# A change to a kernel

A Trainium2 kernel in raw Bass. Each change is traced through the code before it is run; then its result is given, and at the end why.

## The inputs

From the reference program:

~~~python
D_MODEL = 1024
BATCH = 1
SEQ = 256
DEPTH = 1
CHUNK = 64
N_META = 16
META_PAD = (CHUNK - N_META % CHUNK) % CHUNK
RMS_EPS = 1e-6
GLA_HEADS = 4
GLA_DK = D_MODEL // 8
GLA_DV = D_MODEL // 4
GLA_GATE_RANK = 16
GLA_GATE_NORM = 16.0
GLA_QK = GLA_HEADS * GLA_DK
GLA_VW = GLA_HEADS * GLA_DV
SSD_D_INNER = 2 * D_MODEL
SSD_HEADDIM = 64
SSD_HEADS = SSD_D_INNER // SSD_HEADDIM
SSD_GROUPS = 4
SSD_HPG = SSD_HEADS // SSD_GROUPS
SSD_STATE = 128
SSD_CONV = 4
SSD_BC = SSD_GROUPS * SSD_STATE
SSD_XBC = SSD_D_INNER + 2 * SSD_BC
PEER_HEADS = 8
PEER_N_KEYS = 128
PEER_N_EXPERTS = PEER_N_KEYS * PEER_N_KEYS
PEER_KEY_DIM = 256
PEER_HALF = PEER_KEY_DIM // 2
PEER_TOPK = 16
PEER_BLOCK = 256
IN_SPLITS = (GLA_QK, GLA_QK, GLA_VW, GLA_VW, GLA_GATE_RANK, SSD_D_INNER, SSD_XBC, SSD_HEADS, D_MODEL, D_MODEL)
IN_WIDTH = GLA_QK * 2 + GLA_VW * 2 + GLA_GATE_RANK + SSD_D_INNER + SSD_XBC + SSD_HEADS + 2 * D_MODEL
DEPTH_2 = 2
N_A_LAYERS = DEPTH_2 // 2
RET_HEADS = 4
def setup_inputs(seed=0):
    out = dict(first_inputs(seed))
    for name, value in second_inputs(seed + 1).items():
        if name != "x":
            out[name + "_2"] = value
    return out
def setup_inputs(seed=0):
    import zlib
    import numpy as np
    out = dict(_drawn_inputs(seed))
    spreads = {}
    factors = {'ret_norm_post_2': 3.301, 'kv_norm_2': 4.5, 'sb_norm_pre_2': 4.268, 'sb_norm_post_2': 4.96}
    for name, (base, spread) in spreads.items():
        noise = np.random.default_rng([zlib.crc32(name.encode()), seed]).standard_normal(out[name].shape)
        drawn = base * np.exp(spread * noise) if base else spread * noise
        out[name] = __import__('jax').numpy.asarray(drawn.astype(out[name].dtype))
    for name, factor in factors.items():
        out[name] = (out[name] * factor).astype(out[name].dtype)
    return out
~~~

## The kernel

This version passes the check below. Parts that the changes do not touch are left out, as marked.

~~~python
import math
from contextlib import ExitStack
import numpy as np
import concourse.bass as bass
from concourse import mybir
F32 = mybir.dt.float32
F32R = mybir.dt.float32r
U32 = mybir.dt.uint32
ALU = mybir.AluOpType
ACT = mybir.ActivationFunctionType
AX = mybir.AxisListType
D = 1024
NM = 16
TX = 256
T = NM + TX
NTOP = 16
EPS = 1e-6
CH = 1024
NR = 4
NS = 5
AHEAD = 4
XW = 8 * T + 8 * TX
ARENA = 27648
# ... lines 24 to 33 left out
C_ID, C_SCAN, C_AHEAD, C_IOTA = 0, 128, 128 + 4 * T, 384 + 4 * T
# ... lines 35 to 42 left out
    for which in GATES_XS:
# ... lines 44 to 60 left out
        ("N", "w_kv_2", 1024, 4, 1024), ("N", "sb_w_in_2", 1024, 4, 1024),
        ("N", "sb_w_out_2", 0, 2, 2048),
    ]
def chunk_plan():
    chunks = []
    for kind, name, c0, n, k in tile_order():
        width, rows = (128, 1024) if kind == "T" else (512, 256)
        group = 4 if kind == "T" and k > 1024 else 1
        chunks += [(kind, name, c0 + width * (g + i), kk, k) for g in range(0, n, group) for kk in range(k // rows)
                   for i in range(group)]
    return chunks
PEER_END = next(n for n, c in enumerate(chunk_plan()) if c[1] == "ret_w_in_2")
STREAMS = [("small", 1), ("k", 4), ("q", 4), ("v", 8), ("g", 8), ("bc", 8), ("gx", 32), ("ya", 8), ("z", 16), ("yb", 16), ("out", 8),
           ("pq", 16), ("vg0", 4), ("rope", 16), ("vg", 28), ("y1", 16), ("key", 8), ("query", 8), ("v2", 16), ("sg", 16), ("y2", 16)]
LAST = {name: sum(n for _, n in STREAMS[:i + 1]) - 1 for i, (name, _) in enumerate(STREAMS)}
# ... lines 76 to 81 stand in the diff
RING_AT = {i: n for n, i in enumerate(IN_RING)}
def last_of_pair(n):
    return PEER_END - 1 - (PEER_END - 1 - n) % NS
class Signal:
    def __init__(self, sem):
        self.sem, self.count, self.at = sem, 0, {}
    def up(self, *names):
        self.count += 1
        for name in names:
            self.at[name] = self.count
        return self.sem, 1
    def of(self, *names):
        return self.sem, max(self.at[name] for name in names)
    def now(self):
        return self.sem, self.count
class Counted(Signal):
    def of(self, *names):
        return self.sem, max(self.at.get(name, 1) for name in names)
# ... lines 100 to 104 left out
class Passed:
    def __init__(self, engine):
        self.engine, self.seen = engine, {}
    def wait_ge(self, sem, value):
        if self.seen.get(sem.name, 0) < value:
            self.seen[sem.name] = value
            self.engine.wait_ge(sem, value)
PAUSE = ("pause",)
class Strand:
    def __init__(self, steps):
        self.steps, self.over = steps, False
    def go(self):
        for step in self.steps:
            if step is PAUSE:
# ... lines 119 to 121 left out
def order_of_work():
    done = set()
    at = {"split": 0, "next": 0, "limit": PEER_END, "bank": 0, "steps": 1, "banks": (0, 1, 2, 3)}
    sides, mid, late, pending, mixed = [], [], [], [], []
    def say(*step):
        done.add(step)
        return step
# ... lines 129 to 425 left out
    def out(blk, tt, i, b):
        yield say("out_add", blk, tt, i, b)
        done.add(("h", blk, tt))
    def h_turned(blk):
        for k in range(4 * blk, 4 * blk + 4):
            yield say("h_turn", k)
    def first_half():
        while ("h", 0, 1) not in done:
            yield PAUSE
        yield PAUSE
        yield from h_turned(0)
        yield PAUSE
    side(first_half())
    yield from stream_N("out", 2, 8, out)
    yield from side_all()
# ... lines 441 to 446 stand in the diff
            yield say("top", n, part)
            if part < 4:
                yield PAUSE
    first_topk = Strand(topk(0))
    def first_scores():
        yield say("scores", 0, 1)
        yield from first_topk.go()
    def second_scores():
        yield say("scores", 1, 1)
        side(peer_side())
    def key_scores(f, n):
        yield say("scores", f, n)
    def pq(f, i, b):
        yield say("pq", f, i, b)
        if f < 2:
            mid.append(second_scores() if f else first_scores())
        elif f % 2 and f < 15:
            mid.append(key_scores(f - 1, 2))
    lent = {}
    for n, j in enumerate(SPARE_OF):
# ... lines 467 to 472 stand in the diff
            return all(("split", i) in done for i in lent.get(j, ())) and (j != 6 or ("rows_weighted",) in done)
        if j < TILES:
            return ("scores", 14, 2) in done
        if j < TILES + NS:
            return ("used", last_of_pair(j - TILES)) in done
# ... lines 478 to 487 stand in the diff
        for _ in range(2):
            yield from first_topk.go()
        ahead, n_ahead, m_next, waiting = first_topk, 0, 0, []
        def gathers(limit=256):
            nonlocal m_next
            while m_next < limit and (limit == 8 or ("top", m_next // 16, 3) in done):
                step = gather(m_next)
                if step is None:
                    return
                yield step
                m_next += 1
        def weighed():
            ms = waiting.pop(0)
            if len(ms) > 1 and ("weigh", *ms) not in done:
                yield say("weigh", *ms)
            for x in ms:
                yield ("sum", x, ms[0] if len(ms) > 1 else None)
# ... lines 505 to 511 stand in the diff
        group, quiet, tile, fenced = [], [], None, False
        for m in range(256):
            yield say("dot", m)
            group.append(m)
            if m >= LAST_WIDE + 2 and m % 2 == 0 and at["split"] < PEER_END + NR:
                if not fenced:
                    fenced = True
                    yield say("fence", max(x for x, j in slot_of.items() if TILES <= j < TILES + NS))
                    at["limit"] = len(KINDS)
                yield from split(at["split"])
            if m_next == 256 and ("hold",) not in done:
                yield say("hold")
            if ("scores", 14, 2) not in done:
                for ms in waiting:
# ... lines 526 to 550 left out
            if m == LAST_WIDE + 1:
                tile = Strand(first_tile(max(x for x, j in slot_of.items() if j >= TILES + NS)))
# ... lines 553 to 602 left out
        yield from squares(1, [second_values(c) for c in range(4)])
# ... lines 604 to 607 left out
    tile = Strand(last_tile(max(x for x, j in slot_of.items() if j >= TILES + NS)))
# ... lines 609 to 689 left out
    def key(f, i, b):
        yield say("key", f, i, b)
# ... lines 692 to 696 left out
    yield from stream_T("key", range(8), key)
# ... lines 698 to 777 left out
    yield from stream_N("y2", 2, 16, y2, ready=sb_ready, late=NS)
def build(nc, stream, par, rows, con1, con2, xin, xt, meta, subk, peer_uv, out):
    ctx = ExitStack()
    with ctx:
        def sb(name, shape, dt=F32):
            return ctx.enter_context(nc.sbuf_tensor(name, shape, dt))
        def sem(name):
            return ctx.enter_context(nc.semaphore(name))
        raw = [sb(f"raw{i}", [128, CH]) for i in range(NR)]
        SLAB = sb("SLAB", [128, 2 * NS * CH + 2 * XW])
        slab_at = nc.sbuf_base - 4 * (2 * NS * CH + 2 * XW)
        def in_slab(name, at, n):
            return nc.alloc_sbuf_tensor_at(name, [128, n], F32R, offset=slab_at + 4 * at)
        whi = [in_slab(f"whi{i}", 2 * CH * i, CH) for i in range(NS)]
        wlo = [in_slab(f"wlo{i}", 2 * CH * i + CH, CH) for i in range(NS)]
        XH = in_slab("XH", 2 * NS * CH, XW)
        XL = in_slab("XL", 2 * NS * CH + XW, XW)
        C1 = sb("C1", [128, NC1])
        PAR = sb("PAR", [128, NPAR])
        SM = sb("SM", [128, 512])
        AR = sb("AR", [128, ARENA])
# ... lines 799 to 804 left out
        def place(name, at, n):
            assert at + n <= ARENA, name
            return AR[:, at:at + n]
# ... lines 808 to 844 left out
        GA = place("GA", 7120, 2048).rearrange("p (f t) -> p f t", f=8)
        GB = place("GB", 9168, 2048).rearrange("p (f t) -> p f t", f=8)
        Y = place("Y", 11216, 4096).rearrange("p (i c) -> p i c", i=2)
        BN = place("BN", 15312, 1536).rearrange("p (i c) -> p i c", i=3)
        XD = place("XD", 16848, 1536).rearrange("p (i c) -> p i c", i=3)
        XE = place("XE", 18384, 1024).rearrange("p (i c) -> p i c", i=2)
        CBM = place("CBM", 19408, 512).rearrange("p (b i t) -> p b i t", b=2, i=2)
        M = place("M", 2768, 4096).rearrange("p (b i r t) -> p b i r t", b=2, i=2, r=8)
        SS = place("SS", 19920, 512)
        IN = place("IN", 20432, 512)
        ZS = place("ZS", 20944, 1024).rearrange("p (b c) -> p b c", b=2)
        DY = place("DY", 0, 512).rearrange("p (b i c) -> p b i c", b=2, i=2)
        H = place("H", 25600, 2048).rearrange("p (i d) -> p i d", i=2)
        MXH, MXL = ARR[:, 16848:16848 + 2048], ARR[:, 16848 + 2048:16848 + 4096]
        GW = place("GW", 2048, 1024)
        SUBK = place("SUBK", 6144, 2048)
        HN = place("HN", 0, 2048).rearrange("p (i d) -> p i d", i=2)
        QT = place("QT", 13824, 1024).rearrange("p (b f t) -> p b f t", b=2, f=2)
        S = [place(f"S{i}", 8192 + 2048 * i, 2048).rearrange("p (f k) -> p f k", f=16) for i in range(2)]
        TV = place("TV", 12288, 32).rearrange("p (s k) -> p s k", s=2)
        TI = place("TI", 12320, 32).rearrange("p (s k) -> p s k", s=2)
        TF = place("TF", 12352, 32).rearrange("p (s k) -> p s k", s=2)
        BV = place("BV", 12384, 16)
        BI = place("BI", 12400, 16)
        AB = place("AB", 12416, 32).rearrange("p (s k) -> p s k", s=2)
        AF = place("AF", 12448, 32).rearrange("p (s k) -> p s k", s=2)
        SEL = place("SEL", 12480, 32).rearrange("p (s k) -> p s k", s=2)
        CAND = place("CAND", 12512, 256)
        EQ = place("EQ", 12768, 512).rearrange("p (s k a) -> p s k a", s=2, k=16)
        DG = place("DG", 13280, 512).rearrange("p (b c) -> p b c", b=4)
        IDX, WT, AV, CC = (C1[:, C_SCAN + 256 * j:C_SCAN + 256 * j + 256].rearrange("p (i n) -> p i n", i=2) for j in range(4))
        IDX = IDX.bitcast(U32)
        slots = [place(f"UV{j}", at, 2048) for j, at in enumerate((4096, 14848, 16896, 18944, 20992, 23040, 2048))]
        high = 8 * T
        slots += [SLAB[:, 2 * NS * CH + XW * j + high:2 * NS * CH + XW * j + high + 2048] for j in range(2)]
# ... lines 880 to 891 stand in the diff
        CS = place("CS", 13824, 512)
        K2 = place("K2", 2048, NC2)
        DN = place("DN", 25088, 256).rearrange("p (i c) -> p i c", i=2)
        QR = place("QR", 4608, 4096).rearrange("p (f t) -> p f t", f=16)
        VN = place("VN", 8704, 4096).rearrange("p (i c) -> p i c", i=2)
        SGR = place("SGR", 12800, 4096).rearrange("p (i c) -> p i c", i=2)
        ON = place("ON", 16896, 4096).rearrange("p (i c) -> p i c", i=2)
        RX = place("RX", 20992, 1536).rearrange("p (j t) -> p j t", j=6)
        GR = place("GR", 23296, 1024)
        VNH = ARR[:, 8704:12800].rearrange("p (i c) -> p i c", i=2)
        VNL = [XH[:, 8 * TX:16 * TX], XL[:, 8 * TX:16 * TX]]
        SC = place("SC", 0, 384)
        SCH = ARR[:, 22528:23296].rearrange("p (b c) -> p b c", b=2)
        SCL = ARR[:, 24320:25088].rearrange("p (b c) -> p b c", b=2)
# ... lines 906 to 931 left out
            if which == "ret":
                return XH, XL, ret_at[f]
            return (XH, XL, TX * f) if f < 8 else (*wide_spare, TX * (f - 8))
        def pick_of(m):
            h, i = divmod(m // 16, 2)
            return i, 16 * h + m % 16
        def picks_of(ms):
            i, c = pick_of(ms[0])
            return i, slice(c, pick_of(ms[-1])[1] + 1)
        s_raw = [sem(f"tile_loaded{i}") for i in range(NR)]
        s_extra = {i: sem(f"tile_ahead{i}") for i in EXTRA}
        s_x0, s_x1, s_meta, s_con1, s_par, s_d, s_h = (sem(n) for n in ("x0_loaded", "x1_loaded", "meta_loaded", "con1_loaded", "par_loaded",
                                                                      "d_loaded", "h_loaded"))
        s_xt = [sem(f"features_loaded{j}") for j in range(2)]
# ... lines 946 to 952 stand in the diff
            return s_raw[RING_AT[i] % NR], 16 * (RING_AT[i] // NR + 1)
        def tensor_program(pe, hi, lo, prod, side, act, dve, pool):
            on = Passed(pe)
            free, slot_of, uses, summed = {}, {}, {}, {}
            pe_ssd = None
            def triple(o, sh, sl, mh, ml, first, last):
                pe.matmul(o, sh, mh, start=first, stop=False)
                pe.matmul(o, sh, ml, start=False, stop=False)
                return pe.matmul(o, sl, mh, start=False, stop=last)
            def bank(b):
                if free.get(b):
                    on.wait_ge(*free[b])
            def features(key, at, stride=TX, xh=XH, xl=XL):
                offset = at if isinstance(at, list) else [at + stride * k for k in range(16)]
                return lambda k, t0, n: (xh[:, offset[k] + t0:offset[k] + t0 + n], xl[:, offset[k] + t0:offset[k] + t0 + n], dve.of((key, k)))
# ... lines 968 to 971 left out
            moving = {"qkv": raw_x, "g": raw_x, "conv": x, "gx": x, "z": x, "ya": features("o_x", 8 * T), "yb": features("yT", y_at),
                      "out": features("mix", 0, TX, MXH, MXL), "pq": features("h_turn", 0), "rope": features("tile_turned1", 0),
                      "vg0": features("tile_turned0", 0), "vg": features("tile_turned1", 0), "y1": features("ret_x", ret_at), "key": features("xkv", 0),
# ... lines 975 to 985 left out
            for step, *at in order_of_work():
# ... lines 987 to 997 left out
                elif step == "T":
# ... lines 999 to 1034 left out
                    m = triple(ps[b][:, 0:n], whi[i % NS][:, ws], wlo[i % NS][:, ws], xh, xl, k == 0, last)
                    if ends:
                        m.then_inc(*prod.up((i, 1)))
                elif step == "N":
# ... lines 1039 to 1045 left out
                    m = triple(ps[b][:, :], xh, xl, whi[i % NS][:, ws], wlo[i % NS][:, ws], k == 0, last)
# ... lines 1047 to 1221 left out
                elif step == "out_add":
                    blk, tt, i, b = at
                    free[b] = dve.of(("out_add", blk, tt))
                elif step == "h_turn":
                    k, = at
                    b, f = k % 4 + 4 * (1 - k // 4), slice(128 * k, 128 * k + 128)
                    on.wait_ge(*dve.of(("out_add", k // 4, 1)))
                    bank(b)
                    pe.transpose(ps[b][:, 0:128], H[:, 0, f], ident)
                    pe.transpose(ps[b][:, 128:256], H[:, 1, f], ident).then_inc(*side.up(("h_turn", k)))
# ... lines 1232 to 1237 left out
                    h = f0 // 2
                    b = 6 + h % 2
                    on.wait_ge(s_subk, 16)
                    on.wait_ge(*act.of(("pq", f0 + n - 1)))
                    if f0 % 2 == 0:
                        bank(b)
                    for i in range(2):
                        for f in range(f0, f0 + n):
                            j = f % 2
                            m = pe.matmul(ps[b][:, 256 * i + 128 * j:256 * i + 128 * j + 128], QT[:, h % 2, j, 128 * i:128 * i + 128],
                                          SUBK[:, 128 * f:128 * f + 128], start=True, stop=True)
                    m.then_inc(*side.up(("scores", f0 + n - 1)))
                    if (f0 + n) % 2 == 0:
                        free[b] = act.of(("scores", f0 + n - 1))
# ... lines 1252 to 1262 stand in the diff
                    for half in range(2):
                        if c == 0:
                            bank(2 * i + half)
                        t = pe.matmul(ps[2 * i + half][:, :], d, rows_in[:, 512 * half:512 * half + 512], start=c == 0, stop=c == 127)
                        if half == 0 and m == 255:
                            t.then_inc(*side.up("sum_half"))
                    t.then_inc(*side.up(("sum", m), ("sums", i)))
                elif step == "tile_add":
                    i, half = at
                    free[2 * i + half] = dve.of(("tile_add", i, half))
                elif step == "tile_turn":
                    i, k, _ = at
                    b, f = TURNED[i][k], slice(128 * k, 128 * k + 128)
                    on.wait_ge(*dve.of(("tile_add", i, k // 4)))
                    if i or k < 4:
                        bank(b)
                    pe.transpose(ps[b][:, COLUMN[i][k]], H[:, i, f], ident).then_inc(*side.up((f"tile_turn{i}", k)))
# ... lines 1280 to 1327 left out
                elif step == "h_home":
# ... lines 1329 to 1331 left out
                    for i in range(2):
                        m = pe.matmul(ps[b][:, 128 * i:128 * i + 128], H[:, i, 128 * k:128 * k + 128], ident, start=i == 0, stop=False,
# ... lines 1334 to 1346 left out
                elif step == "key":
                    f, i, b = at
                    free[b] = act.of(("key", f))
# ... lines 1350 to 1396 left out
        def scalar_program(a, hi, lo, prod, side, act, dve, pool):
            on = Passed(a)
            slot_of, fence, exp_and_ln = {}, None, False
            def root(name, ss, at=464):
                on.wait_ge(*dve.of(("inverse", name)))
                a.activation(SM[0:ss.shape[0], at:at + ss.shape[1]], ss, ACT.Sqrt).then_inc(*act.up(("sqrt", name)))
            for step, *at in order_of_work():
# ... lines 1404 to 1412 left out
                elif step == "x_roots":
                    on.wait_ge(s_x0, 16)
                    on.wait_ge(*act.now())
                    a.activation(junk[:, 0, :], HX[:, 0, :], ACT.Square, accum_out=ss[:, 0:1]).then_inc(*act.up())
                    on.wait_ge(s_meta, 16)
                    on.wait_ge(*act.now())
                    a.activation(junk[0:16, 0, :], HX[0:16, 2, :], ACT.Square, accum_out=ss[0:16, 2:3]).then_inc(*act.up("x_squares"))
                    root("x", ss[:, 0:3])
# ... lines 1421 to 1427 left out
                elif step == "split":
# ... lines 1429 to 1433 left out
                    if i >= NS:
                        on.wait_ge(*prod.of((i - NS, 1)))
# ... lines 1436 to 1438 left out
                    a.activation(in_two(whi[i % NS][:, :]), src, ACT.Copy).then_inc(*hi.up(i))
# ... lines 1440 to 1509 left out
                elif step == "att_squares":
# ... lines 1511 to 1514 left out
                    for h in range(4):
# ... lines 1516 to 1518 left out
                        a.activation(oN[:, h * 256:h * 256 + 256], o, ACT.Square,
                                     accum_out=SM[:, 16 + h:17 + h]).then_inc(*act.up(("att_squares", i)))
                elif step == "att_norm":
                    root(("att", at[0]), SM[:, 16:20])
# ... lines 1523 to 1583 left out
                elif step == "z":
# ... lines 1585 to 1587 left out
                    a.activation(ZS[:, tt, :], Y[:, tt, 512 * blk:512 * blk + 512], ACT.Square,
                                 accum_out=SM[:, c:c + 1]).then_inc(*act.up(("z", blk, tt)))
                elif step == "y_root":
                    g, = at
                    root(("y", g), SM[:, 16 + 2 * g:(20 if g == 0 else 18 + 2 * g)])
                elif step == "yT":
                    f, = at
                    on.wait_ge(*side.of(("yT", f)))
                    on.wait_ge(*prod.of((LAST["z"] if f >= 8 else LAST["ya"], 1)))
                    a.activation(XH[:, y_at[f]:y_at[f] + TX], ps[4 + f % 4][:, 0:TX], ACT.Copy, scale=par_(P_SSDN + f)).then_inc(*act.up(("yT", f)))
                elif step == "mix":
                    f, = at
                    on.wait_ge(*dve.of(("yb", f)))
                    a.activation(MXH[:, TX * f:TX * f + TX], GA[:, f, :], ACT.Copy, scale=0.5).then_inc(*act.up(("mix", f)))
                elif step == "out_add":
                    blk, tt, i, b = at
                    if blk == 0:
                        on.wait_ge(*dve.of(("out_add", 0, tt)))
                        a.activation(HN[:, tt, 0:512], H[:, tt, 0:512], ACT.Square, accum_out=SM[:, 24 + tt:25 + tt]).then_inc(*act.up())
                elif step == "h_turn":
                    k, = at
                    on.wait_ge(*side.of(("h_turn", k)))
                    on.wait_ge(*prod.of((LAST["yb"], 1)))
                    a.activation(XH[:, TX * k:TX * k + TX], ps[k % 4 + 4 * (1 - k // 4)][:, 0:TX], ACT.Copy,
                                 scale=par_(P_FFN + k)).then_inc(*act.up(("h_turn", k)))
                elif step == "h_root":
                    for i in range(2):
                        on.wait_ge(*dve.of(("out_add", 1, i)))
                        a.activation(HN[:, i, 512:1024], H[:, i, 512:1024], ACT.Square,
                                     accum_out=SM[:, 26 + i:27 + i]).then_inc(*act.up("h_squares"))
                    root("h", SM[:, 24:26])
                elif step == "pq":
                    f, i, b = at
                    on.wait_ge(*prod.of((i, 1)))
                    if f >= 4:
                        on.wait_ge(*side.of(("scores", f // 2 * 2 - 3)))
                    a.copy(QT[:, f // 2 % 2, f % 2, :], ps[b][:, 0:TX]).then_inc(*act.up(("pq", f)))
                elif step == "scores":
                    f0, n = at
                    b, j0 = 6 + f0 // 2 % 2, f0 % 2
                    on.wait_ge(*side.of(("scores", f0 + n - 1)))
                    on.wait_ge(*dve.of(("root", "h")))
                    if f0 >= 8:
                        on.wait_ge(*lo.of(EXTRA[10 if f0 >= 12 else 7]))
                    for i in range(2):
                        a.activation(S[i][:, f0:f0 + n, :],
                                     ps[b][:, 256 * i + 128 * j0:256 * i + 128 * (j0 + n)].rearrange("p (f k) -> p f k", f=n),
                                     ACT.Copy, scale=SM[:, 24 + i:25 + i]).then_inc(*act.up(*[("scores", f) for f in range(f0, f0 + n)]))
                elif step == "top":
                    n, part = at
                    if part == 4:
                        h, i = divmod(n, 2)
                        on.wait_ge(*dve.of(("best", n)))
                        a.activation(WT[:, i, 16 * h:16 * h + 16], BV, ACT.Exp, bias=SM[:, 28:29],
                                     accum_out=SM[:, 29:30]).then_inc(*act.up(("weights", n)))
                elif step == "gelu":
                    i, c = picks_of(at)
                    on.wait_ge(*dve.of(("dot", at[-1])))
                    a.activation(CC[:, i, c], AV[:, i, c], ACT.Gelu_apprx_tanh, scale=SM[:, 24 + i:25 + i]).then_inc(*act.up(("gelu", at[0])))
                elif step == "sum":
                    m, group = at
                    if group is not None:
                        i, c = pick_of(m)
# ... lines 1651 to 1653 left out
                        a.activation(DG[:, m % 4, :], ident, ACT.Copy, scale=CC[:, i, c:c + 1]).then_inc(*act.up(("diagonal", m)))
# ... lines 1655 to 1661 left out
                elif step == "tile_square":
# ... lines 1663 to 1666 left out
                    a.activation(J, H[:, i, 512 * half:512 * half + 512], ACT.Square, accum_out=SM[:, c:c + 1]).then_inc(*act.up())
                elif step == "tile_square2":
# ... lines 1669 to 1672 left out
                    a.activation(J, HN[:, i, 512 * half:512 * half + 512], ACT.Square, accum_out=SM[:, c:c + 1]).then_inc(*act.up("tile_squares"))
                elif step == "mid_roots":
                    root("mid", SM[:, 16:20])
# ... lines 1676 to 1697 left out
                elif step == "ret_root":
                    root("ret", SM[:, 16:24])
# ... lines 1700 to 1721 left out
                elif step in ("y1", "y2"):
# ... lines 1723 to 1726 left out
                    a.activation(J2, ps[b][:, :], ACT.Square, accum_out=SM[:, c:c + 1]).then_inc(*act.up((step, blk, tt)))
                elif step == "ret_rms":
                    root("ret_y", SM[:, 24:26])
# ... lines 1730 to 1739 left out
                elif step == "ret_post":
                    for half in range(2):
                        for i in range(2):
# ... lines 1743 to 1745 left out
                            a.activation(J2, H[:, i, 512 * half:512 * half + 512], ACT.Square,
                                         accum_out=SM[:, c:c + 1]).then_inc(*act.up("h2_squares"))
                    root("h2", RH)
                elif step == "key":
                    f, i, b = at
                    on.wait_ge(*prod.of((i, 1)))
                    a.copy(KS[:, f, :], ps[b][:, 0:TX]).then_inc(*act.up(("key", f)))
# ... lines 1753 to 1788 left out
                elif step == "sb_root":
                    tt, = at
                    root(("sb_y", tt), SM[:, 24 + tt:25 + tt], 464 + tt)
        def vector_program(v, hi, lo, prod, side, act, dve, pool):
            on = Passed(v)
            slot_of, landed, uses = {}, {}, {}
            def root(name, sq, n, eps=EPS):
# ... lines 1796 to 1802 left out
            def newton(name, sq, w, y):
# ... lines 1804 to 1808 left out
                v.scalar_tensor_tensor(sq, sq, 1.5, y, ALU.add, ALU.mult).then_inc(*dve.up(("root", name)))
# ... lines 1810 to 1824 left out
            def pairs(name, i, h, c):
# ... lines 1826 to 1828 left out
                v.tensor_single_scalar(AB[:, 0, c].bitcast(U32), BI[:, c].bitcast(U32), 4, ALU.logical_shift_right).then_inc(*dve.up())
                v.tensor_single_scalar(AB[:, 1, c].bitcast(U32), BI[:, c].bitcast(U32), 15, ALU.bitwise_and).then_inc(*dve.up())
                on.wait_ge(*dve.now())
                v.tensor_copy(AF[:, :, c], AB[:, :, c].bitcast(U32)).then_inc(*dve.up())
# ... lines 1833 to 1840 left out
                v.scalar_tensor_tensor(IDX[:, i, 16 * h + c.start:16 * h + c.stop], SEL[:, 0, c], 128.0, SEL[:, 1, c],
                                       ALU.mult, ALU.add).then_inc(*dve.up(name))
            for step, *at in order_of_work():
# ... lines 1844 to 1852 left out
                elif step == "x_roots":
# ... lines 1854 to 1857 left out
                    root("x", ss[:, 0:3], D)
# ... lines 1859 to 1879 left out
                elif step == "split":
# ... lines 1881 to 1883 left out
                    v.tensor_tensor(in_two(wlo[i % NS][:, :]), src, in_two(whi[i % NS][:, :]).bitcast(F32), ALU.subtract).then_inc(*lo.up(i))
# ... lines 1885 to 1992 left out
                elif step == "att":
                    i, = at
                    part = ps[7][:, 0:256].rearrange("p (h t) -> p h t", h=4)
                    mask = C1[:, C_AHEAD:C_AHEAD + 256].bitcast(U32).rearrange("p (h t) -> p h t", h=4)
# ... lines 1997 to 1999 left out
                elif step == "att_norm":
                    i, = at
                    on.wait_ge(*act.of(("att_squares", i)))
                    root(("att", i), SM[:, 16:20], 256, SM[:, 400 + i:401 + i])
# ... lines 2004 to 2083 left out
                elif step == "y_root":
# ... lines 2085 to 2087 left out
                    root(("y", g), SM[:, 16 + 2 * g:18 + 2 * groups[-1]], 512)
# ... lines 2089 to 2111 left out
                elif step == "out_add":
                    blk, tt, i, b = at
                    h = H[:, tt, 512 * blk:512 * blk + 512]
                    on.wait_ge(*prod.of((i, tt)))
                    on.wait_ge(s_h, 16)
                    v.tensor_tensor(h, h, ps[b][:, :], ALU.add).then_inc(*dve.up(("out_add", blk, tt)))
# ... lines 2118 to 2123 left out
                elif step == "h_root":
                    on.wait_ge(*act.of("h_squares"))
                    v.tensor_tensor(SM[:, 24:26], SM[:, 24:26], SM[:, 26:28], ALU.add).then_inc(*dve.up())
                    root("h", SM[:, 24:26], D)
                elif step == "top":
                    n, part = at
                    h, i = divmod(n, 2)
                    idx, w = BI.bitcast(U32), WT[:, i, 16 * h:16 * h + 16]
                    if part < 2:
                        on.wait_ge(*act.of(("scores", 2 * h + part)))
                        v.engine_nop().then_inc(*dve.up())
                        best16(TV[:, part, :], TI[:, part, :].bitcast(U32), S[i][:, 2 * h + part, :])
                    elif part == 2:
                        on.wait_ge(*dve.now())
                        v.tensor_copy(TF, TI.bitcast(U32)).then_inc(*dve.up())
                        v.tensor_tensor(CAND.rearrange("p (a b) -> p a b", a=16), TV[:, 0, :].unsqueeze(2).broadcast_to([128, 16, 16]),
                                        TV[:, 1, :].unsqueeze(1).broadcast_to([128, 16, 16]), ALU.add).then_inc(*dve.up())
                        if n == 0:
# ... lines 2142 to 2145 left out
                            pairs("first_picks", i, h, slice(0, 8))
                        else:
                            on.wait_ge(*act.of(("weights", n - 1)))
                            best16(BV, idx, CAND)
                            on.wait_ge(*dve.now())
                            v.tensor_scalar(SM[:, 28:29], BV[:, 0:1], -1.0, None, ALU.mult).then_inc(*dve.up(("best", n)))
                    elif part == 3:
                        if n == 0:
                            v.match_replace(CAND, BV[:, 0:8], CAND, NEG).then_inc(*dve.up())
                            on.wait_ge(*dve.now())
                            v.max(BV[:, 8:16], CAND).then_inc(*dve.up())
                            on.wait_ge(*dve.now())
                            v.max_index(idx[:, 8:16], BV[:, 8:16], CAND).then_inc(*dve.up())
                            v.tensor_scalar(SM[:, 28:29], BV[:, 0:1], -1.0, None, ALU.mult).then_inc(*dve.up(("best", n)))
                        pairs(("picks", n), i, h, slice(8 if n == 0 else 0, 16))
                    else:
                        on.wait_ge(*act.of(("weights", n)))
# ... lines 2163 to 2181 stand in the diff
                    i, c = picks_of(at)
                    on.wait_ge(*act.of(("gelu", at[0])))
                    on.wait_ge(*dve.of(("weights", at[0] // 16)))
                    v.tensor_tensor(CC[:, i, c], CC[:, i, c], WT[:, i, c], ALU.mult).then_inc(*dve.up(("weigh", at[0])))
                elif step == "sum":
                    m, group = at
                    if group is None:
                        i, c = pick_of(m)
                        on.wait_ge(*act.of(("gelu", m)))
                        on.wait_ge(*side.of(("sum", m - 4)))
                        v.tensor_scalar(DG[:, m % 4, :], ident, CC[:, i, c:c + 1], WT[:, i, c:c + 1], ALU.mult, ALU.mult).then_inc(
                            *dve.up(("diagonal", m)))
                elif step == "tables_in":
                    v.tensor_tensor(SM[:, 32:40], par_(P_FIN, 8), par_(P_RPRE, 8), ALU.mult).then_inc(*dve.up("final_gain"))
                elif step == "tile_add":
                    i, half = at
                    h = H[:, i, 512 * half:512 * half + 512]
# ... lines 2199 to 2206 left out
                elif step == "tile_gain":
                    i, half = at
                    c = slice(512 * half, 512 * half + 512)
                    on.wait_ge(s_rows, GAINS["final"])
                    on.wait_ge(*dve.of(("tile_add", i, half)))
                    v.tensor_tensor(HN[:, i, c], H[:, i, c], gfin[:, c], ALU.mult).then_inc(*dve.up(("tile_gain", i, half)))
                elif step == "mid_roots":
# ... lines 2214 to 2226 left out
                    root("mid", SM[:, 16:20], None)
# ... lines 2228 to 2252 left out
                elif step == "h_final":
                    on.wait_ge(*dve.of("mid_roots"))
                    for i in range(2):
                        v.scalar_tensor_tensor(H[:, i, :], H[:, i, :], SM[:, 16 + i:17 + i], gfin, ALU.mult, ALU.mult).then_inc(*dve.up("h_final"))
# ... lines 2257 to 2286 left out
                elif step == "ret_root":
# ... lines 2288 to 2290 left out
                    root("ret", var, 1.0)
# ... lines 2292 to 2305 left out
                elif step in ("y1", "y2"):
# ... lines 2307 to 2315 left out
                    on.wait_ge(s_rows, GAINS["ret_post" if step == "y1" else "sb_post"])
# ... lines 2317 to 2319 left out
                elif step == "ret_rms":
                    v.tensor_tensor(SM[:, 24:26], SM[:, 24:26], SM[:, 26:28], ALU.add).then_inc(*dve.up())
                    root("ret_y", SM[:, 24:26], D)
# ... lines 2323 to 2335 left out
                elif step == "ret_post":
                    on.wait_ge(*side.of("h_home"))
                    for half in range(2):
                        for i in range(2):
                            c = slice(512 * half, 512 * half + 512)
                            v.scalar_tensor_tensor(H[:, i, c], YR[:, i, c], SM[:, 24 + i:25 + i], H[:, i, c], ALU.mult, ALU.add).then_inc(
# ... lines 2342 to 2344 left out
                    root("h2", RH, D)
# ... lines 2346 to 2361 left out
                elif step == "two_keys":
                    h, = at
                    ks = KS[:, h:h + 2, :]
                    on.wait_ge(*act.of(("key", h + 1)))
# ... lines 2366 to 2395 left out
                    for i in range(2):
                        o = ON[:, i, 256 * h:256 * h + 256]
                        v.tensor_tensor(o, o, SGR[:, i, 256 * h:256 * h + 256], ALU.mult).then_inc(*dve.up(("sb_gate", h)))
                elif step == "sb_root":
                    tt, = at
                    newton(("sb_y", tt), SM[:, 24 + tt:25 + tt], SM[:, 440 + tt:441 + tt], SM[:, 464 + tt:465 + tt])
                elif step == "sb_post":
                    tt, = at
                    on.wait_ge(*dve.now())
                    for half in range(2):
                        c = slice(512 * half, 512 * half + 512)
                        v.scalar_tensor_tensor(OUT[:, tt, c], YS[:, tt, c], SM[:, 24 + tt:25 + tt], H[:, tt, c], ALU.mult, ALU.add).then_inc(
                            *dve.up(("out", tt, half)))
        def pool_program(g, hi, lo, prod, side, act, dve, pool):
# ... lines 2410 to 2423 stand in the diff
                    elif j < TILES:
                        on.wait_ge(*side.of(("scores", 15)))
                    elif j < TILES + NS:
                        on.wait_ge(*prod.of((last_of_pair(j - TILES), 1)))
# ... lines 2428 to 2434 stand in the diff
            def load(n):
                if n < len(IN_RING):
                    if n >= NR:
                        on.wait_ge(*lo.of(IN_RING[n - NR]))
                    if held:
                        on.wait_ge(*held)
                    sp.dma_start(raw[n % NR][:, :], stream[IN_RING[n]]).then_inc(s_raw[n % NR], 16)
            uses = {}
            for step, *at in order_of_work():
                if step == "begin":
                    half = 8 + 4 * T
                    load(0)
                    sp.dma_start(XT[:, 0:half], xt[:, 0:half]).then_inc(s_xt[0], 16)
                    sp.dma_start(XT[:, half:8 + 8 * T], xt[:, half:8 + 8 * T]).then_inc(s_xt[1], 16)
# ... lines 2449 to 2454 left out
                elif step == "split":
                    i, = at
                    if i >= PEER_END and held is None:
# ... lines 2458 to 2484 left out
                elif step == "h_in":
                    on.wait_ge(*side.of(("xs_turn", 3, 1)))
                    sp.dma_start(H[:, :, :], x_tiles).then_inc(s_h, 16)
                elif step == "gain_in":
                    on.wait_ge(*dve.of(("yb", 7)))
                    sp.dma_start(GW, rows[0:1, B_FFN:B_FFN + 1024].broadcast_to([128, 1024])).then_inc(s_rows, 16)
                    on.wait_ge(*dve.of(("mix", 7)))
                    sp.dma_start(SUBK, subk).then_inc(s_subk, 16)
                elif step == "gather":
                    m, j, _ = at
                    uses[j] = uses.get(j, 0) + 1
                    if m == 255:
                        final_gather = (s_uv[j], 16 * uses[j])
# ... lines 2498 to 2501 left out
                elif step == "tables_in":
                    on.wait_ge(*side.of(("scores", 15)))
                    sp.dma_start(CS, con2[:, E_COS:E_COS + 512]).then_inc(s_cs, 16)
                    on.wait_ge(*dve.of(("picks", 15)))
                    sp.dma_start(gfin, rows[0:1, B_FIN:B_FIN + 1024].broadcast_to([128, 1024])).then_inc(s_rows, 16)
# ... lines 2507 to 2510 left out
                elif step == "post_in":
                    if at[0] == 0:
                        on.wait_ge(*dve.of("h_final"))
                        sp.dma_start(GR, rows[0:1, B_RPOST:B_RPOST + 1024].broadcast_to([128, 1024])).then_inc(s_rows, 16)
                elif step == "ret_post":
                    on.wait_ge(*dve.of(("ret_post", 1, 1)))
                    sp.dma_start(GR, rows[0:1, B_SPOST:B_SPOST + 1024].broadcast_to([128, 1024])).then_inc(s_rows, 16)
# ... lines 2518 to 2530 left out
        for counted in counts:
            signals.append(Signal(counted.sem))
# ... lines 2533 to 2539 left out
def lay_stream(inp):
# ... lines 2541 to 2549 left out
    out = np.zeros((len(chunks), 128, CH), np.float32)
    for n, (kind, name, c0, kk, k) in enumerate(chunks):
        width, rows = (128, 1024) if kind == "T" else (512, 256)
        tile = mats[name][kk * rows:kk * rows + rows, c0:c0 + width]
        out[n] = tile.reshape(rows // 128, 128, width).transpose(1, 0, 2).reshape(128, CH)
# ... lines 2555 to 2577 left out
def lay_features(inp):
    both = np.concatenate([np.asarray(inp["meta_tokens"]), np.asarray(inp["x"])[0]], axis=0)
    turned = both.T.reshape(8, 128, T).transpose(1, 0, 2).reshape(128, 8 * T)
    return np.concatenate([columns(inp["ln_mix_w"]), turned], axis=1)
# ... lines 2582 to 2610 left out
def lay_out(inp):
    c1, c2 = shape_constants()
    return {
# ... lines 2614 to 2622 left out
        "peer_uv": np.concatenate([np.asarray(inp["peer_u"])[0], np.asarray(inp["peer_v"])[0]], axis=1),
    }
def kernel(**inputs):
# ... lines 2626 to 2629 left out
    for name, a in lay_out(inputs).items():
# ... lines 2631 to 2637 left out
~~~

## The check

Each version is built for the chip and then run in the instruction-level simulator with its race detector on. The run must end, and the outputs must be finite and agree with the reference within bounds. A version can fail by a data race, a semaphore race, a deadlock, NaN or inf, wrong values, a read of memory that it has not written, or a refusal by the build. The simulator fills memory that was never written with NaN and refuses most reads of bytes that still belong to an earlier tile.

## Change 1, to the kernel above

~~~diff
--- before.py
+++ after.py
@@ -76,6 +76,7 @@
 KINDS = [c[0] for c in chunk_plan()]
 FIRST_PQ = LAST["out"] + 1
 EARLY, TILES, SLOTS = 9, 10, 17
+HALVES = {SLOTS: (1, 2), SLOTS + 1: (7, 8), SLOTS + 2: (3, 4)}
 SPARE_OF = (7, 7, 6, 4, 4, 5, 5, None, 0, 0, None)
 EXTRA = [FIRST_PQ + NR + n for n in range(len(SPARE_OF))]
 IN_RING = [i for i in range(len(KINDS)) if i not in EXTRA]
@@ -441,6 +442,7 @@
     def second_half():
         yield from h_turned(1)
         yield say("h_root")
+        yield say("rows_weighted")
     mid.append(second_half())
     def topk(n):
         for part in range(5):
@@ -467,6 +469,11 @@
         lent.setdefault(j, []).append(EXTRA[n])
     holds, slot_of = {}, {}
     def slot_free(j):
+        if j in HALVES:
+            return j not in holds and all(p in holds and ("dot", holds[p]) in done for p in HALVES[j])
+        for e, lenders in HALVES.items():
+            if j in lenders and e in holds and ("expert", holds[e]) not in done:
+                return False
         if j in holds:
             return ("expert", holds[j]) in done
         if j < EARLY:
@@ -478,10 +485,13 @@
         return ("used", PEER_END - 1) in done
     def gather(m):
         names = [j for j in range(SLOTS if m < LAST_WIDE else TILES) if slot_free(j)]
+        if m < 32:
+            names += [j for j in HALVES if slot_free(j)]
         if not names:
             return None
-        j = min(names, key=lambda j: holds.get(j, -1))
-        before = holds.get(j)
+        j = min(names, key=lambda j: (j not in HALVES, holds.get(j, -1)))
+        before = max([holds[p] for p in HALVES[j]] if j in HALVES else
+                     [holds[e] for e in (j, *HALVES) if e in holds and (e == j or j in HALVES[e])], default=None)
         slot_of[m], holds[j] = j, m
         return say("gather", m, j, before)
     def peer_side():
@@ -505,7 +515,6 @@
                 done.add(("expert", x))
         yield from gathers(8)
         yield from first_topk.go()
-        yield say("rows_weighted")
         yield from gathers()
         for _ in range(4):
             yield PAUSE
@@ -880,12 +889,18 @@
         slots += [SUBK]
         slots += [SLAB[:, 2048 * j:2048 * j + 2048] for j in range(NS)]
         slots += [SLAB[:, 2 * NS * CH + XW * j:2 * NS * CH + XW * j + 2048] for j in range(2)]
+        first_halves = lambda pair, c: pair.rearrange("p (a c) -> p a c", a=2)[:, :, c:c + 1024]
+        slots += [first_halves(AR[:, 14848:18944], 0), first_halves(SLAB[:, 2 * NS * CH:2 * NS * CH + 2 * XW], high),
+                  first_halves(AR[:, 18944:23040], 0)]
+        def row_half(j, n):
+            return slots[j][:, n, :] if j in HALVES else slots[j][:, 1024 * n:1024 * n + 1024]
         spare = [(SLAB, 2 * NS * CH + high), (SLAB, 2 * NS * CH + high + CH), (AR, 3072), (AR, 20992), (AR, 22016), (AR, 23040), (AR, 24064),
                  None, (AR, 4096), (AR, 5120), None]
         in_two = lambda ap: ap.rearrange("p (a c) -> p a c", a=2)
         late_scores = in_two(place("S", 8192, 4096))
         extra = {i: in_two(home[0][:, home[1]:home[1] + CH]) for i, home in zip(EXTRA, spare) if home}
         extra[EXTRA[7]], extra[EXTRA[10]] = late_scores[:, :, 1024:1536], late_scores[:, :, 1536:2048]
+        HALF_ROWS = SM[:, 500:506].bitcast(U32).rearrange("p (e n) -> p e n", e=3)
         iota16 = C1[:, C_IOTA:C_IOTA + 16]
         gfin = place("gfin", 9216, 1024)
         J = place("J", 10240, 512)
@@ -946,7 +961,7 @@
         s_scr, s_subk, s_cs, s_con2, s_rows, s_out = (sem(n) for n in ("acum_stored", "subk_loaded", "cos_sin_loaded", "con2_loaded",
                                                                         "gains_loaded", "out_stored"))
         s_bc = [sem(f"acum_spread{i}") for i in range(2)]
-        s_uv = [sem(f"expert_rows{j}") for j in range(SLOTS)]
+        s_uv = [sem(f"expert_rows{j}") for j in range(SLOTS + len(HALVES))]
         sems = {n: sem(n) for n in ("hi_done", "lo_done", "product_done", "pe_side_done", "act_done", "dve_done", "pool_done")}
         GAINS = {"ffn": 16, "final": 32, "ret_post": 48, "sb_post": 64}
         def raw_count(i):
@@ -1252,11 +1267,11 @@
                 elif step == "gather":
                     m, j, _ = at
                     slot_of[m], uses[j] = j, uses.get(j, 0) + 1
-                    summed[m] = (s_uv[j], 16 * uses[j])
+                    summed[m] = (s_uv[j], 32 if j in HALVES else 16 * uses[j])
                 elif step == "sum":
                     m, group = at
                     i, c = pick_of(m)
-                    d, rows_in = DG[:, m % 4, :], slots[slot_of[m]][:, 1024:2048]
+                    d, rows_in = DG[:, m % 4, :], row_half(slot_of[m], 1)
                     h, k = divmod(c, 16)
                     on.wait_ge(*(dve.of(("diagonal", m)) if group is None else act.of(("diagonal", m))))
                     on.wait_ge(*summed[m])
@@ -2163,19 +2178,21 @@
                         v.reciprocal(SM[:, 29:30], SM[:, 29:30]).then_inc(*dve.up())
                         on.wait_ge(*dve.now())
                         v.tensor_scalar(w, w, SM[:, 29:30], None, ALU.mult).then_inc(*dve.up(("weights", n)))
-                elif step == "rows_weighted":
-                    on.wait_ge(s_rows, GAINS["ffn"])
-                    for i in range(2):
-                        v.tensor_tensor(HN[:, i, :], H[:, i, :], GW, ALU.mult).then_inc(*dve.up("rows_weighted"))
                 elif step == "gather":
                     m, j, _ = at
+                    if j in HALVES:
+                        i, c = pick_of(m)
+                        on.wait_ge(*dve.of("first_picks" if m < 8 else ("picks", m // 16)))
+                        for n in range(2):
+                            v.tensor_scalar(HALF_ROWS[:, j - SLOTS, n:n + 1], IDX[:, i, c:c + 1], 2.0, float(n), ALU.mult, ALU.add).then_inc(
+                                *dve.up(("half_rows", j)))
                     slot_of[m], uses[j] = j, uses.get(j, 0) + 1
-                    landed[m] = (s_uv[j], 16 * uses[j])
+                    landed[m] = (s_uv[j], 32 if j in HALVES else 16 * uses[j])
                 elif step == "dot":
                     m, = at
                     i, c = pick_of(m)
-                    u = slots[slot_of[m]][:, 0:1024]
-                    on.wait_ge(*dve.of("rows_weighted"))
+                    u = row_half(slot_of[m], 0)
+                    on.wait_ge(*pool.of("rows_weighted"))
                     on.wait_ge(*landed[m])
                     v.tensor_tensor_reduce(u, u, HN[:, i, :], 1.0, 0.0, ALU.mult, ALU.add, AV[:, i, c:c + 1]).then_inc(*dve.up(("dot", m)))
                 elif step == "weigh":
@@ -2410,14 +2427,21 @@
             on = Passed(g)
             uses = {}
             for step, *at in order_of_work():
-                if step == "gather":
+                if step == "rows_weighted":
+                    on.wait_ge(s_rows, GAINS["ffn"])
+                    on.wait_ge(*dve.of(("out_add", 1, 1)))
+                    for i in range(2):
+                        g.tensor_tensor(HN[:, i, :], H[:, i, :], GW, ALU.mult).then_inc(*pool.up("rows_weighted"))
+                elif step == "gather":
                     m, j, before = at
                     i, c = pick_of(m)
                     on.wait_ge(*(dve.of("first_picks") if m < 8 else dve.of(("picks", m // 16))))
-                    if before is not None:
+                    if j in HALVES:
+                        on.wait_ge(*dve.of(("dot", before)))
+                    elif before is not None:
                         on.wait_ge(*side.of(("sum", before)))
                     elif j < EARLY:
-                        on.wait_ge(*(dve.of("rows_weighted") if j == 6 else dve.of(("root", "h"))))
+                        on.wait_ge(*(pool.of("rows_weighted") if j == 6 else dve.of(("root", "h"))))
                         on.wait_ge(*prod.of((LAST["out"], 1)))
                         if j in SPARE_OF:
                             on.wait_ge(*lo.of(max(e for e, of in zip(EXTRA, SPARE_OF) if of == j)))
@@ -2428,7 +2452,13 @@
                     else:
                         on.wait_ge(*prod.of((PEER_END - 1, 1)))
                     uses[j] = uses.get(j, 0) + 1
-                    g.indirect_dma_start(slots[j], None, peer_uv, bass.IndirectOffsetOnAxis(ap=IDX[:, i, c:c + 1], axis=0)).then_inc(s_uv[j], 16)
+                    if j in HALVES:
+                        on.wait_ge(*dve.of(("half_rows", j)))
+                        for n in range(2):
+                            row = bass.IndirectOffsetOnAxis(ap=HALF_ROWS[:, j - SLOTS, n:n + 1], axis=0)
+                            g.indirect_dma_start(row_half(j, n), None, peer_uv.rearrange("e (a c) -> (e a) c", a=2), row).then_inc(s_uv[j], 16)
+                    else:
+                        g.indirect_dma_start(slots[j], None, peer_uv, bass.IndirectOffsetOnAxis(ap=IDX[:, i, c:c + 1], axis=0)).then_inc(s_uv[j], 16)
         def sync_program(sp, hi, lo, prod, side, act, dve, pool):
             on = Passed(sp)
             held, put_off = None, []
~~~

### Trace

1. The diff, hunk by hunk.
- `HALVES` adds three pseudo-slots, 17, 18 and 19, lent by slots (1,2), (7,8) and (3,4).
- `second_half` now says `rows_weighted` right after `h_root`; the `say` between `first_topk.go()` and `gathers()` is removed.
- `slot_free` and `gather` handle lenders and borrowers; halves are offered only for m < 32, with a new `before`.
- `slots` gains three [128, 2, 1024] views of AR and SLAB; `row_half` and `HALF_ROWS` (SM columns 500 to 505) are new.
- `s_uv` grows from 17 to 20 semaphores.
- TensorE: `summed` is 32 for halves, and the rows come from `row_half(...,1)`.
- VectorE: `rows_weighted` is removed, `HALF_ROWS` is written, and `dot` waits on `pool`.
- Pool: `rows_weighted` is a `g.tensor_tensor` from H and GW into HN; waits are changed and each half-slot gets two indirect DMAs.

2. Slot geometry. The list holds 7 + 2 + 1 + 5 + 2 = 17 entries, so the appended views are 17, 18 and 19.
Slot 17 covers AR 14848:18944 with a stride of 2048: 14848:15872 and 16896:17920, the first halves of slots 1 and 2.
Slot 19 gives 18944:19968 and 20992:22016, the first halves of slots 3 and 4.
For 18, XW = 2176 + 2048 = 4224 and `high` = 2176, so its halves are columns 2176:3200 of each XW region, the first halves of slots 7 and 8. The indices agree.

3. Row indices. A row of `peer_uv` is u then v, 1024 each. Under `"e (a c) -> (e a) c"`, u is row 2e and v is row 2e + 1. `HALF_ROWS` is `IDX*2.0 + n`, at most 2·16383 + 1 = 32767, exact in fp32.
VectorE waits for `first_picks` or `picks` before reading IDX, and Pool waits for `("half_rows", j)`, whose recorded count is that of the second write. This closes.
Whether SM 500 to 505 have another user lies partly in left-out lines; the printed users reach 464 plus a few columns.

4. Can a lender be overwritten while its v half is needed? A half-slot is taken only when both lenders' `dot` is done, and it writes only u halves. Pool waits `dve.of(("dot", before))` with the larger lender m; dots go in order of m with increasing counts, so both u halves are dead. The v halves at columns 1024:2048 are untouched.
When lender 1 is wanted again, `slot_free` demands `("expert", holds[17])`, and `before` is the larger of holds[1] and holds[17]. Pool waits for that sum on `side`, and the sums run in order of m. This closes.

5. Two DMAs on one `s_uv[j]`: could a wait pass too early? A half-slot is used once, because `j not in holds` is required. Both consumers wait for 32, the total of two full increments. The Trainium skill's DMA page warns about partial counts when two DMAs share a semaphore; 32 is the full total, so it cannot be met before both have landed. This closes.
`final_gather` concerns m = 255, which never uses a half.

6. Legality of `g.tensor_tensor(HN[:, i, :], H[:, i, :], GW, ALU.mult)`. HN, H and GW are all views of AR in SBUF, so no PSUM operand is given to Pool. The later `dot` waits `pool.of("rows_weighted")`, whose count is that of the second multiply. `pool_done` exists among the seven signals. The readers of HN in `dot` are covered.

7. The inputs of the moved multiply. GW is loaded by `gain_in` into AR 2048:3072, and Pool waits `s_rows` for 16. H is finished by the last `out_add`; Pool waits `dve.of(("out_add", 1, 1))`, and the VectorE count at (1,1) is above those of (0,0), (0,1) and (1,0) if block 1, token tile 1 is the last, as the stream order suggests. The inputs look covered.

8. The output of the moved multiply. HN is AR 0:2048, i.e. [128, 2, 1024]. Who else writes it around this time?
ScalarE at `out_add` with blk 0 runs `a.activation(HN[:, tt, 0:512], H[:, tt, 0:512], ACT.Square, accum_out=...)`.
ScalarE at `h_root` runs `a.activation(HN[:, i, 512:1024], H[:, i, 512:1024], ACT.Square, accum_out=...).then_inc(*act.up("h_squares"))`.
The elementwise output is scratch, but it is a real write of HN. Question: does anything place the Pool writes after these squares?

9. The old ordering. VectorE at `h_root` did `on.wait_ge(*act.of("h_squares"))`, and the removed `rows_weighted` block came later on that same engine. All ScalarE writes of HN had therefore completed before the old multiply. The explicit waits of the old block named only `s_rows`; this protection came from its position on VectorE.

10. The new ordering. The printed Pool block has exactly two waits, `s_rows` at `GAINS["ffn"]` and `dve.of(("out_add", 1, 1))`. The Pool loop's only other branch is `gather`, and gathers come later than this step, so no earlier Pool wait can carry ScalarE's progress.
The step follows `h_root` in `order_of_work`, but the engines run separate streams, so that position orders nothing across them.
The VectorE count for `out_add` (1,1) cannot include `h_squares`: ScalarE's i = 1 square itself waits `dve.of(("out_add", 1, 1))`, so that square comes after the event Pool waits for.

11. By hand. VectorE finishes `out_add` (1,1). Pool may start i = 0, writing AR 0:1024, then i = 1, writing AR 1024:2048.
ScalarE has the block-1 `h_turn` copies of k = 4 to 7 ahead of `h_root`, each waiting for a TensorE transpose that also waits on `out_add` (1,1). Only after them does it write the squares to HN columns 512:1024 (i = 0) and 1536:2048 (i = 1).
Does ScalarE wait on Pool in this branch? Its printed waits before the squares are `dve.of(("out_add", 1, i))` only. Both engines write the same bytes with no edge either way.
The values are in danger too: a square landing after the product would leave H² where the dots read H·GW. The race itself does not depend on who wins.

12. Could a later wait repair this? VectorE's wait on `h_squares` protects VectorE alone; Pool does not wait for `("root", "h")` before `rows_weighted`. Its first such wait is in a gather, after both multiplies were issued. The `dot` waits order the readers, not the two writers.

13. Remaining place: `slot_free(6)` now sees `rows_weighted` earlier. Slot 6 is AR 2048:4096 and contains GW; its gather waits `pool.of("rows_weighted")`, the completion of the last GW read. It also waits for the lent split at AR 3072. This closes.

14. Weighing. The half-slot machinery holds in its views, indices, counts and reuse; only the SM columns stay partly unseen. The moved multiply lost the wait on `h_squares`, so Pool's HN writes and ScalarE's Square writes into HN columns 512:1024 of both tiles are unordered on every schedule. This occurs before any expert row is used, so wrong values from it would come later. The forecast is a data race on HN.

Verdict before the run: it fails with a data race (chance of passing: 4 in 100).

### Result

The version failed with a data race.

~~~text
RaceCondition: Single-core race (core 0)
WRITE(AR) without proper synchronization with prior op WRITE(AR) which is Pool instruction #6, but this WRITE is only synchronized with Pool instructions through #4.
Prior Instruction I-13259 :  PL TensorTensor wait:S[dve_done]>=343 out=[dt.float32@AR_set:[[27648, 128], [1, 1024]]] in=[dt.float32@AR_set+25600:[[27648, 128], [1, 1024]], dt.float32@AR_set+2048:[[27648, 128], [1, 1024]]] op=AluOpType.mult  update:S[pool_done]++1
Current Instruction I-8331 : ACT Activation wait:S[dve_done]>=342 out=[dt.float32@AR_set+512:[[27648, 128], [1, 512]], dt.float32@SM_set+26:[[512, 128], [1, 1]]] in=[dt.float32@AR_set+26112:[[27648, 128], [1, 512]], 0, 1, 0] func=ActivationFunctionType.Square  update:S[act_done]++1
~~~

## Why change 1 failed

Another version passed the same check. Against the failing version:

~~~diff
--- before.py
+++ after.py
@@ -869,6 +869,7 @@
         SUBK = place("SUBK", 6144, 2048)
         HN = place("HN", 0, 2048).rearrange("p (i d) -> p i d", i=2)
         QT = place("QT", 13824, 1024).rearrange("p (b f t) -> p b f t", b=2, f=2)
+        spent = [place("spent", c, 1024).rearrange("p (i c) -> p i c", i=2) for c in (8192, 13824)]
         S = [place(f"S{i}", 8192 + 2048 * i, 2048).rearrange("p (f k) -> p f k", f=16) for i in range(2)]
         TV = place("TV", 12288, 32).rearrange("p (s k) -> p s k", s=2)
         TI = place("TI", 12320, 32).rearrange("p (s k) -> p s k", s=2)
@@ -1618,7 +1619,7 @@
                     blk, tt, i, b = at
                     if blk == 0:
                         on.wait_ge(*dve.of(("out_add", 0, tt)))
-                        a.activation(HN[:, tt, 0:512], H[:, tt, 0:512], ACT.Square, accum_out=SM[:, 24 + tt:25 + tt]).then_inc(*act.up())
+                        a.activation(spent[0][:, tt, :], H[:, tt, 0:512], ACT.Square, accum_out=SM[:, 24 + tt:25 + tt]).then_inc(*act.up())
                 elif step == "h_turn":
                     k, = at
                     on.wait_ge(*side.of(("h_turn", k)))
@@ -1628,7 +1629,7 @@
                 elif step == "h_root":
                     for i in range(2):
                         on.wait_ge(*dve.of(("out_add", 1, i)))
-                        a.activation(HN[:, i, 512:1024], H[:, i, 512:1024], ACT.Square,
+                        a.activation(spent[1][:, i, :], H[:, i, 512:1024], ACT.Square,
                                      accum_out=SM[:, 26 + i:27 + i]).then_inc(*act.up("h_squares"))
                     root("h", SM[:, 24:26])
                 elif step == "pq":
~~~

The diff moves `rows_weighted` from VectorE to Pool, where it waits only for `s_rows` and `dve.of(("out_add", 1, 1))`. Its multiplies write `HN`.

At `h_root`, ScalarE uses `HN[:, i, 512:1024]` as throwaway output of Square. It waits only on `out_add` (1, i), never on Pool. The message names the pair for i = 0. The Pool multiply writes AR 0:1024 after `dve_done` 343, and the Activation writes AR 512:1024 after 342. Neither wait covers the other engine's write.

The rule is from the code and the message: two engines' writes to the same bytes need an edge. In the passing kernel the multiply stood on VectorE, behind `on.wait_ge(*act.of("h_squares"))` at `h_root`.

The repair adds `spent` and sends the Squares to AR 13824 (`spent[1]`) and AR 8192 (`spent[0]`). ScalarE then no longer writes `HN` there, so this is a cure. Those columns are `QT` and part of `S`, which the printed lines later fill from ScalarE itself.

A chip would be exposed too: the skill says engines run in parallel and unsynchronized access is a real hazard. ScalarE's later Square could leave H² where the dots read H·GW (not run).

The trace in hindsight. The forecast was right. Steps 8 to 11 decided it: Square writes real bytes of `HN`, and the Pool block waits on nothing from ScalarE. The message confirms this for i = 0, with waits 343 and 342. The trace's i = 1 pair has the same missing edge but is not named. Step 7 rested in part on the assumed stream order for (1, 1) being last, and step 3 left the other users of `SM` 500 to 505 open because lines are left out. The passing version keeps the half-slots, their paired DMAs and `HALF_ROWS`, and it passes the check, so the simulator found no fault in them.

To carry over. When a compute step moves to another engine, list every earlier write to its output, including the discarded elementwise output of an `accum_out` activation, and find the wait that the old engine had passed in its place.
